# A change to a kernel

A Trainium2 kernel in raw Bass. Each change is traced through the code before it is run; then its result is given, and at the end why.

## The inputs

From the reference program:

~~~python
D_MODEL = 1024
BATCH = 1
SEQ = 1024
DEPTH = 1
DEC_BATCH = 8
DEC_SEQ = 16
PAST_LEN = 256
CHUNK = 64
N_HEADS_A = 16
HEAD_DIM = 64
D_ATT = N_HEADS_A * HEAD_DIM
D_RNN = D_MODEL
N_RNN_BLOCKS = 16
RNN_BLOCK = D_RNN // N_RNN_BLOCKS
CONV_WIDTH = 4
RGLRU_C = 8.0
N_GROUPS = 4
EXPERTS_PER_GROUP = 8
N_EXPERTS = N_GROUPS * EXPERTS_PER_GROUP
TOP_K = 2
D_EXPERT = 512
Q_BLOCK = 128
MOE_BLOCK = 128
FORGET_BIAS_INIT = 2.0
EPS = 1e-6
D_IN = 3 * D_ATT + N_HEADS_A + 2 * D_RNN
SPLITS = [D_ATT, 2 * D_ATT, 3 * D_ATT, 3 * D_ATT + N_HEADS_A, 3 * D_ATT + N_HEADS_A + D_RNN]
kernel_name = 'fox_rglru_hmoe_stream_step'
~~~

The reference program's inputs, by name, type and shape:

~~~text
x_prompt: float32 [1, 1024, 1024]
x_sample: float32 [8, 16, 1024]
cache_k: float32 [1, 8, 256, 16, 64]
cache_v: float32 [1, 8, 256, 16, 64]
cache_logf: float32 [1, 8, 256, 16]
state_conv: float32 [1, 8, 3, 1024]
state_h: float32 [1, 8, 1024]
c_prompt: float32 [1, 1024]
c_sample: float32 [8, 1024]
w_mod: float32 [1, 1024, 6144]
b_mod: float32 [1, 6144]
norm1: float32 [1, 1024]
w_in: float32 [1, 1024, 5136]
b_f: float32 [1, 16]
conv_w: float32 [1, 4, 1024]
conv_b: float32 [1, 1024]
w_r: float32 [1, 16, 64, 64]
b_r: float32 [1, 1024]
w_i: float32 [1, 16, 64, 64]
b_i: float32 [1, 1024]
rglru_lambda: float32 [1, 1024]
w_gate: float32 [1, 1024, 2048]
b_gate: float32 [1, 2048]
w_pa: float32 [1, 1024, 1024]
w_pb: float32 [1, 1024, 1024]
w_out: float32 [1, 1024, 1024]
norm2: float32 [1, 1024]
w_rg: float32 [1, 1024, 4]
b_rg: float32 [1, 4]
w_re: float32 [1, 1024, 32]
b_re: float32 [1, 32]
w1: float32 [1, 32, 1024, 512]
w3: float32 [1, 32, 1024, 512]
w2: float32 [1, 32, 512, 1024]
norm_f: float32 [1024]
~~~

## The kernel

This version passes the check below. Parts that the changes do not touch are left out, as marked.

~~~python
from contextlib import ExitStack
import concourse.bass as bass
from concourse import mybir
from concourse.alu_op_type import AluOpType as ALU
F32 = mybir.dt.float32
I32 = mybir.dt.int32
U32 = mybir.dt.uint32
F32R = mybir.dt.float32r
ACT = mybir.ActivationFunctionType
AX_X = mybir.AxisListType.X
P = 128
D = 1024
CH = D // P
SEQ = 1024
DB, DS = 8, 16
SMP = DB * DS
TOK = SEQ + SMP
NT = TOK // P
PT_ = SEQ // P
PAST = 256
LK = PAST + DS
H, HD = 16, 64
NC_ = DB + 1
G3 = 3
# ... lines 25 to 32 left out
BIG = 3.0e38
# ... lines 34 to 39 left out
        self.eng, self.sem, self.base, self.n = eng, sem, 0, 0
# ... lines 41 to 47 left out
def trunk(nc, a, o):
    (y_p, y_s, k_p, v_p, lf_p, cv_p, h_p, k_s, v_s, lf_s, cv_s, h_s) = o
    with ExitStack() as ctx:
        sems = {}
        def sem(name):
            if name not in sems:
                sems[name] = nc.alloc_semaphore(name=name)
            return sems[name]
# ... lines 56 to 62 left out
        def sb(name, shape, dt=F32):
# ... lines 64 to 70 left out
        WR = sb("weights", [P, 8192])
# ... lines 72 to 95 left out
        ident = sb("ident", [P, P])
# ... lines 97 to 100 left out
        cT = sb("cT", [P, CH, 32])
# ... lines 102 to 115 left out
        PS = ctx.enter_context(nc.psum_tensor("PS", [P, 8, 512], F32))
        def banks(b, n, parts=P):
            return PS[0:parts, b:b + n, :].rearrange("p b n -> p (b n)")
# ... lines 119 to 126 left out
        def spread(row, parts=P):
# ... lines 128 to 163 left out
        qb, kb = ([view(WR, 2048 + TOK * (2 * j + k), TOK) for j in range(2)] for k in range(2))
        sP = [[view(R4, 2 * D * k + (D - P * k) * hh, D - P * k) for hh in range(2)] for k in range(2)]
        Bt = [view(R4, 4 * D - 2 * P + 2 * D * j, 2, D) for j in range(2)]
        PTb = [[view(R4, 8 * D - 2 * P + 512 * hh, 512) for hh in range(2)], [view(R3, 8 * D + 512 * hh, 512) for hh in range(2)]]
        kst = view(mixtmp, 2 * P, NT, P)
        mod_v = [vtok[:, 4 * s:4 * s + 4, 0:512] for s in range(2)]
        mrow = [view(mixtmp, (2 + NT) * P + 1024 * (1 - k), 512) for k in range(2)]
        mn, ls, rl = small[:, 16:32], small[:, 32:48], small[:, 48:64]
# ... lines 172 to 225 left out
        def columns(whole, off, width=P):
# ... lines 227 to 230 left out
        def pieces(chunk, off, width):
            return view(R1, 0, CH, TOK)[:, chunk:chunk + D // width, off:off + width]
# ... lines 233 to 257 left out
        LAST = NT - 1
# ... lines 259 to 327 left out
        copy, tt, ts, stt = nc.vector.tensor_copy, nc.vector.tensor_tensor, nc.vector.tensor_scalar, nc.vector.scalar_tensor_tensor
        act, mm, tr = nc.scalar.activation, nc.tensor.matmul, nc.tensor.transpose
        def lo_of(eng, lo, x, hi):
            return eng.tensor_tensor(lo, x, hi.bitcast(F32), ALU.subtract)
        def product3(out, lh, ll, rh, rl, ready=None):
# ... lines 333 to 343 left out
        with nc.Block() as block:
            @block.sync
            def _(e):
# ... lines 347 to 414 left out
            def _(e):
# ... lines 416 to 424 left out
                for q in range(4):
                    rows_ = slice(32 * q, 32 * q + 32)
# ... lines 427 to 443 left out
            def _(e):
# ... lines 445 to 450 left out
                def rms_tile(t):
# ... lines 452 to 457 left out
                    act(rms[:, j:j + 1], ssq[:, j:j + 1], ACT.Sqrt, scale=1.0 / D, bias=eps).then_inc(sem("rms"), 1)
                def put_h(t):
                    e.wait_ge(sem("xn_T"), t + 1)
                    act(hTh[:, :, t * P:(t + 1) * P], banks(4 + 2 * (t % 2), 2).rearrange("p (c n) -> p c n", c=CH), ACT.Copy).then_inc(sem("h_hi"), 1)
# ... lines 462 to 474 left out
                act(B1[0], banks(4, 2), ACT.Copy).then_inc(sem("b1"), 1)
                e.wait_ge(sem("bc_s"), 1)
                act(B1[1], banks(0, 2), ACT.Copy).then_inc(sem("b1"), 1)
# ... lines 478 to 499 left out
                for n in range(G3):
                    e.wait_ge(sem("f_mm"), n + 1)
                    act(fz[:, n * NG:(n + 1) * NG], PS[0:H, 4 + n, 0:NG], ACT.Identity, bias=bf[:]).then_inc(sem("fz"), 1)
# ... lines 503 to 507 left out
                act(t8[:], t8[:], ACT.Exp, scale=-1.0).then_inc(sem("sp"), 1)
                e.wait_ge(sem("fa"), 1)
                act(fa, fa, ACT.Exp, scale=-1.0).then_inc(sem("fa"), 1)
                e.wait_ge(sem("sp"), 2)
                act(t8[:], t8[:], ACT.Ln, bias=ones[:, 0:1]).then_inc(sem("sp"), 1)
                e.wait_ge(sem("fa"), 2)
                act(fa, fa, ACT.Ln, bias=ones[0:H, 0:1]).then_inc(sem("fa"), 1)
                for q in range(NT + 1, 2 * NT, 2):
# ... lines 516 to 521 left out
                    if q == NT + 5:
                        e.wait_ge(sem("clf_ps"), 1)
                        act(Fs[:, :, 0:PAST], banks(4, 4, H).rearrange("p (b n) -> p b n", b=DB), ACT.Copy).then_inc(sem("Fs_old"), 1)
                for n in range(G3):
                    e.wait_ge(sem("q0_mm"), n + 1)
                    act(qb[0][:, n * NG:(n + 1) * NG], PS[:, 4 + n, 0:NG], ACT.Copy, scale=-(HD ** -0.5)).then_inc(sem("q0_ev"), 1)
            @block.vector
            def _(e):
# ... lines 530 to 533 left out
                copy(cT[:, :, 0:NC_], PS[:, 0, 0:CH * NC_].rearrange("p (c r) -> p c r", c=CH)).then_inc(sem("cT"), 1)
                nc.vector.memset(onesw, 1.0).then_inc(sem("onesw"), 1)
                def norm_tile(t):
# ... lines 537 to 541 left out
                    if t == 0 or t == PT_:
                        e.wait_ge(sem("b1"), k + 1)
                    e.wait_ge(sem("xn_scaled"), t + 1)
                    tt(xn[j], xn[j], B1[k], ALU.add).then_inc(sem("xn_made"), 1)
                def put_h(t):
                    cols = slice(t * P, (t + 1) * P)
                    e.wait_ge(sem("h_hi"), t + 1)
                    lo_of(nc.vector, hTl[:, :, cols], banks(4 + 2 * (t % 2), 2).rearrange("p (c n) -> p c n", c=CH), hTh[:, :, cols]).then_inc(sem("h_lo"), 1)
# ... lines 550 to 561 left out
                stt(out=A1[0], in0=banks(6, 2), scalar=1.0, in1=N1, op0=ALU.add, op1=ALU.mult).then_inc(sem("a1"), 1)
# ... lines 563 to 570 left out
                stt(out=A1[1], in0=banks(2, 2), scalar=1.0, in1=N1, op0=ALU.add, op1=ALU.mult).then_inc(sem("a1"), 1)
# ... lines 572 to 590 left out
                ts(lf, fz, 0.0, None, ALU.min).then_inc(sem("lf0"), 1)
# ... lines 592 to 601 left out
                ts(sp4, pT[:, :, R_LAM], -1.0, 0.0, ALU.mult, ALU.max).then_inc(sem("spd"), 1)
# ... lines 603 to 605 left out
                ts(sp8[:], sp4, -8.0, None, ALU.mult).then_inc(sem("spd"), 1)
                e.wait_ge(sem("spd"), 3)
                ts(sp4, sp4, 4.0, None, ALU.mult).then_inc(sem("sp4"), 1)
# ... lines 609 to 620 left out
                for n in range(G3):
                    e.wait_ge(sem("k0_mm"), n + 1)
                    copy(kb[0][:, n * NG:(n + 1) * NG], PS[:, n, 0:NG]).then_inc(sem("k0_ev"), 1)
            @block.tensor
            def _(e):
# ... lines 626 to 630 left out
                e.wait_ge(sem("cT"), 1)
# ... lines 632 to 638 left out
                for k, done in enumerate(("bc_p", "bc_s")):
                    for q in range(4):
                        rows_ = slice(32 * q, 32 * q + 32)
                        last = mm(PS[:, 4 * (1 - k) + q, :], sel[rows_, k, :], mrow0[rows_, :], start=True, stop=True)
                    last.then_inc(sem(done), 1)
                def turn_tile(t):
                    e.wait_ge(sem("xn_made"), t + 1)
                    if t < 2:
                        e.wait_ge(sem("a1" if t else "b1"), 1)
# ... lines 648 to 652 left out
                def v_product(q):
# ... lines 654 to 660 left out
                    else:
                        e.wait_ge(sem("b1" if q < 2 else "a1"), 2)
# ... lines 663 to 673 left out
                for c in range(CH):
                    last = tr(PS[:, 7, c * NR:(c + 1) * NR], prow[:, c * P:(c + 1) * P], ident[0:NR, 0:NR])
                last.then_inc(sem("pT_ps"), 1)
                e.wait_ge(sem("wf_lo"), 1)
                for n in range(G3):
                    cols = slice(n * NG, (n + 1) * NG)
                    product3(PS[:, 4 + n, 0:NG], lambda c: wfh[:, c, :], lambda c: wfl[:, c, :],
                             lambda c: hTh[:, c, cols], lambda c: hTl[:, c, cols]).then_inc(sem("f_mm"), 1)
                for q in range(NT, 2 * NT):
                    v_product(q)
                    if q == NT + 2:
                        e.wait_ge(sem("lf"), 1)
                        e.wait_ge(sem("pT"), 1)
                        for k in range(NT):
                            last = tr(PS[:, 7, CH * NR + k * H:CH * NR + (k + 1) * H], lf[:, k * P:(k + 1) * P], ident[0:H, 0:H])
                        last.then_inc(sem("lfT_ps"), 1)
                    if q == NT + 4:
# ... lines 691 to 693 left out
                        for b in range(DB):
                            for k in range(2):
                                last = tr(PS[0:H, 4 + b // 2, (b % 2) * PAST + k * P:(b % 2) * PAST + (k + 1) * P], clf[:, b, k, :], ident[:])
                        last.then_inc(sem("clf_ps"), 1)
                e.wait_ge(sem("Fs_old"), 1)
                for g in range(2 * G3):
                    keys, n = divmod(g, G3)
                    if n == 0:
                        e.wait_ge(sem("w0_lo"), keys + 1)
                    if g == G3:
                        e.wait_ge(sem("v_evA"), NT)
                        e.wait_ge(sem("v_evD"), NT)
                    wl, wh = (wkl, wkh) if keys else (wql, wqh)
                    cols = slice(n * NG, (n + 1) * NG)
                    product3(PS[:, n if keys else 4 + n, 0:NG], lambda c: wh[:, c, :], lambda c: wl[:, c, :],
                             lambda c: hTh[:, c, cols], lambda c: hTl[:, c, cols]).then_inc(sem("k0_mm" if keys else "q0_mm"), 1)
        clear_semaphores()
# ... lines 711 to 760 stand in the diff
            def _(e):
                def pair_weights(p, keys):
                    if p > 1:
                        e.wait_ge(sem("kg_mm" if keys else "qg_mm"), (p - 1) * G3)
                    e.dma_start(wk if keys else wq, w_in[:, :, p * P + (W_K if keys else W_Q):(p + 1) * P + (W_K if keys else W_Q)]).then_inc(sem("wk_in" if keys else "wq_in"), 16)
                def pair_sums(p):
                    if p >= 2:
                        for hh in range(2):
                            e.wait_ge(sem(f"ttr{hh}"), (p - 1) * PT_)
                    for hh in range(2):
                        e.dma_start(Bt[p % 2][:, hh, :], spread(F_d[2 * p + hh:2 * p + hh + 1, :])).then_inc(sem(f"Bt_in{p % 2}"), 16)
                def keys_out(p):
                    e.wait_ge(sem("ev0"), use[0]["k", p, 2] + 1)
                    e.wait_ge(sem("ev1"), use[1]["k", p, 1] + 1)
                    e.dma_start(k_p[0, 0].rearrange("(t p) h d -> p t (h d)", p=P)[:, :, p * P:(p + 1) * P], kst[:, 0:PT_, :]).then_inc(sem("k_out"), 16)
                    e.dma_start(k_s[0].rearrange("b t h d -> (b t) (h d)")[:, p * P:(p + 1) * P], kst[:, PT_, :]).then_inc(sem("k_out"), 16)
                def rows_out(p, k):
                    e.wait_ge(sem("ot_ev"), p * PT_ + 2 * k + 2)
# ... lines 779 to 795 left out
                def mod_weights(u):
                    if u >= 2:
                        e.wait_ge(sem("modv_mm"), u - 1)
                    group, c = 1 + u // CH, u % CH
                    e.dma_start(mod_v[u % 2], w_mod[:, c, 2 * D * group:2 * D * (group + 1)].rearrange("p (q n) -> p q n", q=4)).then_inc(sem(f"modv_w{u % 2}"), 16)
                for keys in (False, True):
                    pair_weights(1, keys)
                for p in range(CH):
# ... lines 804 to 824 left out
                    if p == CH - 1:
                        for hh in range(2):
                            e.wait_ge(sem(f"ttr{hh}"), GS)
# ... lines 828 to 835 left out
                    if p == CH - 2:
                        e.wait_ge(sem("kg_mm"), (CH - 1) * G3)
                        sample_keys(0)
                        for hh in range(2):
                            e.wait_ge(sem(f"ttr{hh}"), (CH - 1) * PT_)
# ... lines 841 to 855 left out
                def panels(m):
                    for k, (s, off) in enumerate((("xb_mm", W_X), ("gb_mm", W_G))):
                        if m is not None:
                            e.wait_ge(sem(s), m * 3)
                        e.dma_start(wx[k], w_in[:, :, bass.ds((0 if m is None else m) * P + off, P)]).then_inc(sem(f"wx_in{k}"), 16)
# ... lines 861 to 880 left out
                def panel_in(k):
# ... lines 882 to 891 left out
                    w, off = {"gate": (w_gate, D * q), "oa": (w_pa, 0), "ob": (w_pb, 0)}[kind]
                    e.dma_start(wm[mix_slot[k]], w[:, :, x % CH * P + off:(x % CH + 1) * P + off]).then_inc(sem(f"wm_in{mix_slot[k]}"), 16)
# ... lines 894 to 935 left out
            def _(e):
                def split_qk(p, keys):
                    e.wait_ge(sem("qk_hi"), p * 2 + keys - 1)
                    lo_of(e, wkl if keys else wql, wk if keys else wq, wkh if keys else wqh).then_inc(sem("qk_lo"), 1)
                def sample_part(p, keys):
                    if p:
                        e.wait_ge(sem("k_ev" if keys else "q_ev"), p * G3)
                    e.tensor_copy((kTs if keys else qTs)[:, p, :], (kb if keys else qb)[p % 2][:, SEQ:TOK]).then_inc(sem("qs_cp"), 1)
# ... lines 944 to 952 left out
                e.wait_ge(sem("ot_ev"), GS)
# ... lines 954 to 958 left out
                for b in range(DB):
# ... lines 960 to 964 left out
                    e.tensor_copy(qbd[j][0:HD, :, 0:DS], qTs[0:HD, :, cols]).then_inc(sem("qbd"), 1)
                    e.tensor_copy(qbd[j][HD:P, :, DS:2 * DS], qTs[HD:P, :, cols]).then_inc(sem("qbd"), 1)
# ... lines 967 to 1015 left out
                for n in range(G3):
                    with e.Fori(0, CH // 2 - (n == G3 - 1)) as i:
                        for j in range(2):
                            row_sum(n, i, j)
                row_sum(G3 - 1, CH // 2 - 1, 0)
            @block.scalar
            def _(e):
                count = e.alloc_register("count")
                def split_qk(p, keys):
                    e.wait_ge(sem("wk_in" if keys else "wq_in"), p * 16)
                    act(wkh if keys else wqh, wk if keys else wq, ACT.Copy).then_inc(sem("qk_hi"), 1)
                def put_q(p, n):
                    e.wait_ge(sem("qg_mm"), (p - 1) * G3 + n + 1)
# ... lines 1029 to 1055 stand in the diff
                exps(0, 0)
                put_keys_out(0)
# ... lines 1058 to 1082 stand in the diff
                    act(kcT[b % 2][:, 0:4, 0:PAST], banks(0, 2).rearrange("p (c n) -> p c n", c=4), ACT.Copy).then_inc(sem("kc_A"), 1)
                def exps(b, g):
                    q = 2 * (b % 2) + g
                    e.wait_ge(sem("s_ttr"), 2 * b + g + 1)
                    act(sS[b % 2][:, g, :], sS[b % 2][:, g, :], ACT.Exp, scale=-1.0, bias=mn[:, q:q + 1], accum_out=ls[:, q:q + 1]).then_inc(sem("s_exp"), 1)
                def put_probs(b, g):
                    e.wait_ge(sem("s_tp"), 2 * b + g + 1)
                    act(PTs[b % 2][:, g, :, :], PS[:, 6, 0:3 * P].rearrange("p (k n) -> p k n", k=3), ACT.Copy).then_inc(sem("s_ptA"), 1)
# ... lines 1091 to 1093 left out
                def put_o(b):
                    e.wait_ge(sem("ot2_mm"), b + 1)
                    act(oas[0:HD, :, b * DS:(b + 1) * DS], PS[0:HD, 7, 256:512].rearrange("p (c n) -> p c n", c=CH)[:, :, 0:DS], ACT.Copy).then_inc(sem("so_A"), 1)
# ... lines 1097 to 1099 left out
                exps(0, 0)
                exps(0, 1)
                for t in range(DB):
# ... lines 1103 to 1109 left out
                    if t + 1 < DB:
                        exps(t + 1, 0)
                    put_probs(t, 1)
                    if t + 1 < DB:
                        exps(t + 1, 1)
# ... lines 1115 to 1121 left out
                def gates(i, j):
                    m = i * 2 + j
                    e.wait_ge(sem("scan"), m)
                    for n in range(G3):
# ... lines 1126 to 1130 left out
                        act(rr[:, cols], PS[:, b, 0:NG], ACT.Sigmoid, bias=pT[:, bass.ds(m, 1), R_BR]).then_inc(sem("sig"), 1)
                        act(ii[:, cols], PS[:, b + 1, 0:NG], ACT.Sigmoid, bias=pT[:, bass.ds(m, 1), R_BI]).then_inc(sem("sig"), 1)
# ... lines 1133 to 1135 left out
                    act(Rr, rr, ACT.Exp, scale=sp8[:, bass.ds(m, 1)]).then_inc(sem("decay"), 1)
# ... lines 1137 to 1139 left out
                    act(rr, rr, ACT.Tanh, scale=sp4[:, bass.ds(m, 1)]).then_inc(sem("tanh"), 1)
# ... lines 1141 to 1177 left out
                def put_gate(k):
                    _, x, q = mix_order[k]
# ... lines 1180 to 1182 left out
                    act(sg[x % 4][q], PS[:, panel_bank(k), 0:NG], ACT.Sigmoid, bias=pT[:, x % CH, R_BG + q:R_BG + q + 1]).then_inc(sem("sg"), 1)
                def last_gates(n):
# ... lines 1185 to 1190 left out
                    act(rr[:, cols], PS[:, b, 0:NG], ACT.Sigmoid, bias=pT[:, CH - 1, R_BR:R_BR + 1]).then_inc(sem("sig"), 1)
                    act(ii[:, cols], PS[:, b + 1, 0:NG], ACT.Sigmoid, bias=pT[:, CH - 1, R_BI:R_BI + 1]).then_inc(sem("sig"), 1)
# ... lines 1193 to 1210 left out
                act(Rr, rr, ACT.Exp, scale=sp8[:, CH - 1:CH]).then_inc(sem("decay"), 1)
                e.wait_ge(sem("decay"), CH)
                act(rr, rr, ACT.Tanh, scale=sp4[:, CH - 1:CH]).then_inc(sem("tanh"), 1)
# ... lines 1214 to 1225 left out
                act(hrow, banks(6, 2, 36), ACT.Copy).then_inc(sem("hrow"), 1)
# ... lines 1227 to 1253 left out
                        act(mth[j], mt[j], ACT.Copy).then_inc(sem("mt_first_hi"), 1)
                e.wait_ge(sem("hc_out"), 64)
            @block.vector
            def _(e):
                count, count2 = e.alloc_register("count"), e.alloc_register("count2")
                def put_k(p, n):
                    e.wait_ge(sem("kg_mm"), (p - 1) * G3 + n + 1)
# ... lines 1261 to 1268 stand in the diff
                    p, r = step_of(g)
                    if r == PT_ - 1:
                        if p >= 2:
                            e.wait_ge(sem(f"Bt_in{p % 2}"), p // 2 * 32)
                    else:
                        for hh in range(2):
                            e.wait_ge(sem(f"ttr{hh}"), g)
                    diag = Bt[p % 2][:, :, r * P:(r + 1) * P]
# ... lines 1277 to 1293 stand in the diff
                        e.wait_ge(sem("k_out"), p * 32)
                    if c:
# ... lines 1296 to 1304 stand in the diff
                    e.wait_ge(sem(f"modv_b{k}"), 16)
                    e.wait_ge(sem("modv_mm"), u1)
                    if n:
                        e.wait_ge(sem("modv_row"), n)
                    tt(mrow[k], PS[:, bank, :], mrow[k], ALU.add).then_inc(sem("modv_row"), 1)
                mask(0)
                scores(0, 0)
                scores(0, 1)
                put_keys_out(0, 0)
                mask(1)
# ... lines 1315 to 1343 stand in the diff
                def mask_new(b):
                    e.wait_ge(sem(f"sB_in{b % 2}"), b // 2 * 16 + 16)
                    tt(Bs[b % 2][:, :, PAST:LK], Bs[b % 2][:, :, PAST:LK], causal16[:].rearrange("p (a n) -> p a n", a=1).broadcast_to([P, 2, DS]), ALU.add).then_inc(sem("s_mask"), 1)
                def scores(b, g):
                    q = 2 * (b % 2) + g
                    e.wait_ge(sem("s_mask"), b + 1)
                    e.wait_ge(sem("sqk"), 2 * b + g + 1)
                    nc.vector.tensor_tensor_reduce(out=sS[b % 2][:, g, :], in0=PS[:, 4 + g, 0:LK], in1=Bs[b % 2][:, g, :], scale=1.0, scalar=BIG,
                                                   op0=ALU.add, op1=ALU.min, accum_out=mn[:, q:q + 1]).then_inc(sem("s_ttr"), 1)
                def put_o(b):
                    e.wait_ge(sem("ot2_mm"), b + 1)
                    copy(oas[HD:P, :, b * DS:(b + 1) * DS], PS[HD:P, 7, 256:512].rearrange("p (c n) -> p c n", c=CH)[:, :, DS:2 * DS]).then_inc(sem("so_D"), 1)
                def norm(b, g):
                    q = 2 * (b % 2) + g
                    e.wait_ge(sem("s_exp"), 2 * b + g + 1)
                    nc.vector.reciprocal(rl[:, q:q + 1], ls[:, q:q + 1]).then_inc(sem("s_rl"), 1)
                    e.wait_ge(sem("s_rl"), 2 * b + g + 1)
                    ts(sS[b % 2][:, g, :], sS[b % 2][:, g, :], rl[:, q:q + 1], None, ALU.mult).then_inc(sem("s_pn"), 1)
                put_keys(0)
                mask_new(0)
                scores(0, 0)
                scores(0, 1)
                put_keys(1)
                mask_new(1)
                norm(0, 0)
                norm(0, 1)
                for t in range(DB):
# ... lines 1371 to 1374 left out
                    if t + 1 < DB:
                        scores(t + 1, 0)
                        scores(t + 1, 1)
# ... lines 1378 to 1401 left out
                def recur(i, j):
# ... lines 1403 to 1412 left out
                    b0 = ii[:, SEQ:TOK].rearrange("p (b t) -> p b t", b=DB)[:, :, 0]
# ... lines 1414 to 1441 left out
                def gated(k):
                    _, x, q = mix_order[k]
# ... lines 1444 to 1458 left out
                def split_ob(n):
                    cols = slice(n * NG, (n + 1) * NG)
# ... lines 1461 to 1484 left out
                        e.wait_ge(sem("wo0_hi"), c // 2 + 1)
                        lo_of(nc.vector, wol[0][:, c:c + 2, :], wo[0][:, c:c + 2, :], woh[0][:, c:c + 2, :]).then_inc(sem("wo0_lo"), 1)
                    if k in mt_first:
                        e.wait_ge(sem("mt_first_hi"), mt_first[k] + 1)
                        lo_of(nc.vector, mtl[mt_first[k]], mt[mt_first[k]], mth[mt_first[k]]).then_inc(sem("mt_first_lo"), 1)
                e.wait_ge(sem("mixp"), XS)
                e.wait_ge(sem("mixd1"), XS // 2)
# ... lines 1492 to 1514 stand in the diff
                def turn_keys(p, c):
                    hh = c % 2
                    free_bank(hh, "k", p, c)
# ... lines 1518 to 1543 stand in the diff
                        p, keys, q = 1 + group // (2 * G3), group % (2 * G3) // G3, group % G3
                        if c == 0:
                            if q == 0:
                                e.wait_ge(sem("qk_lo"), p * 2 + keys - 1)
                            if q:
                                e.wait_ge(sem("k_ev" if keys else "q_ev"), (p - 1) * G3 + q)
                            elif keys:
                                e.wait_ge(sem("q_ev"), p * G3)
                            elif p > 1:
                                e.wait_ge(sem("k_ev"), (p - 1) * G3)
                        wl, wh = (wkl, wkh) if keys else (wql, wqh)
                        cols = slice(q * NG, (q + 1) * NG)
                        mm(PS[:, 7, 0:NG], wh[:, c, :], hTl[:, c, cols], start=c == 0, stop=False)
                        mm(PS[:, 7, 0:NG], wl[:, c, :], hTh[:, c, cols], start=False, stop=False)
                        last = mm(PS[:, 7, 0:NG], wh[:, c, :], hTh[:, c, cols], start=False, stop=c == CH - 1)
# ... lines 1559 to 1600 stand in the diff
                    if b:
                        e.wait_ge(sem("kc_A"), b)
                        e.wait_ge(sem("kc_D"), b)
                    for c in range(CH):
                        for k in range(2):
                            o_ = (c % 2) * PAST + k * P
                            last = tr(PS[:, c // 2, o_:o_ + P], kc[b % 2][:, k, c * P:(c + 1) * P], ident[:])
                        if c in (3, 7):
                            last.then_inc(sem("kc_ps"), 1)
                def sample_scores(b):
# ... lines 1611 to 1613 left out
                    for g in range(2):
                        if b:
                            e.wait_ge(sem("s_ttr"), 2 * b + g - 1)
                        for q in range(4):
                            last = mm(PS[32 * q:32 * q + 32, 4 + g, 0:LK], qbd[b % 2][:, 4 * g + q, :], kcT[b % 2][:, 4 * g + q, :], start=True, stop=True)
                        last.then_inc(sem("sqk"), 1)
                def turn_sample_probs(b, g):
# ... lines 1621 to 1623 left out
                    for k in range(2):
                        tr(PS[:, 6, k * P:(k + 1) * P], sS[b % 2][:, g, k * P:(k + 1) * P], ident[:])
                    tr(PS[0:DS, 6, 2 * P:3 * P], sS[b % 2][:, g, PAST:LK], ident[:]).then_inc(sem("s_tp"), 1)
                def sample_products(b):
# ... lines 1628 to 1631 left out
                    for g in range(2):
                        e.wait_ge(sem("s_ptA"), 2 * b + g + 1)
                        for k in range(2):
                            for q in range(4):
                                c, qs = 4 * g + q, slice(q * 32, q * 32 + 32)
                                mm(PS[qs, 7, g * P:(g + 1) * P], PTs[b % 2][:, g, k, qs], vc[b % 2][:, k, c * P:(c + 1) * P], start=k == 0, stop=False)
# ... lines 1638 to 1660 left out
                def gates(i, j, n):
# ... lines 1662 to 1670 left out
                    last.then_inc(sem(f"ri_done{j}") if n == G3 - 1 else sem("ri_mm"), 1)
# ... lines 1672 to 1707 left out
                def panel(k):
# ... lines 1709 to 1713 left out
                    elif kind == "gate":
                        e.wait_ge(sem("xb_ev1"), 4 * (CH // 2))
                        e.wait_ge(sem("gb_ev1"), G3 * (CH // 2))
# ... lines 1717 to 1744 left out
        with nc.Block() as block:
            @block.sync
            def _(e):
# ... lines 1748 to 1752 left out
                for t in range(2, NT):
                    j, n = t % 2, t // 2
                    e.wait_ge(sem(f"out_mm{j}"), n)
                    if t == 2 * NG // P:
                        e.wait_ge(sem("mix_st0"), G3 * CH // 2 * 16)
# ... lines 1758 to 1775 left out
                e.wait_ge(sem("h2_made1"), PT_ // 2)
                load_units(slice(0, 1), 0, (0, 1))
                e.wait_ge(sem("out_mm0"), PT_ // 2 + 1)
                for b in range(DB):
                    e.dma_start(G2[1][b * DS:(b + 1) * DS], spread(mod_d[b + 1:b + 2, bass.ds(5 * D, D)], DS)).then_inc(sem("g2_in"), 16)
                e.wait_ge(sem("h2_made0"), PT_ // 2 + 2)
                load_units(slice(0, 1), 0, (2, 3))
                e.dma_start(G2[0], spread(mod_d[0:1, bass.ds(5 * D, D)])).then_inc(sem("g2_in"), 16)
                e.wait_ge(sem("lg_mm1"), PT_ // 2)
                e.wait_ge(sem("lg_mm0"), PT_ // 2 + 1)
# ... lines 1786 to 1812 left out
            def _(e):
# ... lines 1814 to 1821 left out
                e.memset(g8, -BIG).then_inc(sem("iotas"), 1)
# ... lines 1823 to 1842 left out
                e.wait_ge(sem("h2_out0"), 16 * (PT_ // 2 + 1))
                e.wait_ge(sem("h2_out1"), 16 * (PT_ // 2))
# ... lines 1845 to 1873 left out
                    e.wait_ge(sem("both"), t + 1)
# ... lines 1875 to 1879 left out
            def _(e):
# ... lines 1881 to 1894 left out
                def last_square(h):
# ... lines 1896 to 1898 left out
                    act(junk[:, 512 * h:512 * (h + 1)], x1b[:, LAST, 512 * h:512 * (h + 1)], ACT.Square,
                        accum_out=ssq[:, 0:1] if h else ssq_a).then_inc(sem("ss2_b" if h else "ss2_a"), 1)
# ... lines 1901 to 2002 left out
                def first(t):
                    if t:
                        e.wait_ge(sem("both"), t)
# ... lines 2006 to 2026 left out
            def _(e):
# ... lines 2028 to 2034 left out
                def resid(t):
                    j, n = t % 2, t // 2
                    row = x1b[:, t, :]
# ... lines 2038 to 2042 left out
                def norm(t):
                    j, n = t % 2, t // 2
                    e.wait_ge(sem(f"rms2{j}"), n + 1)
                    nc.vector.reciprocal(rst[:, j:j + 1], rms[:, j:j + 1]).then_inc(sem("h2n"), 1)
                    e.wait_ge(sem(f"pre{j}"), n + 1)
                    e.wait_ge(sem("h2n"), t + 1)
                    stt(out=cut(h2[j], B2[0]), in0=cut(h2[j], B2[0]), scalar=rst[:, j:j + 1], in1=B2[0], op0=ALU.mult, op1=ALU.add).then_inc(sem(f"h2_made{j}"), 1)
                def last_resid(h):
                    row = half_of(x1b[:, LAST, :], h)
# ... lines 2052 to 2277 left out
                    stt(out=acc[j], in0=y01[1][t], scalar=wts[:, 1, t:t + 1], in1=first_ps, op0=ALU.mult, op1=ALU.add).then_inc(sem("both"), 1)
# ... lines 2279 to 2291 left out
            def _(e):
# ... lines 2293 to 2491 left out
~~~

## The check

Each version is built for the chip and then run in the instruction-level simulator with its race detector on. The run must end, and the outputs must be finite and agree with the reference within bounds. A version can fail by a data race, a semaphore race, a deadlock, NaN or inf, wrong values, a read of memory that it has not written, or a refusal by the build. The simulator fills memory that was never written with NaN and refuses most reads of bytes that still belong to an earlier tile. The race detector takes semaphore waits and drains, with what follows from them, as order. Queue order serves between TensorE's matmuls and transposes, except in the row-tile case below; on another engine it does not order a compute instruction's write after an earlier compute instruction's read, whatever the distance. It also counts as data races, when nothing orders them, two engines on one PSUM bank and 32-partition quadrant, reads included; two matmuls from different row tiles of one tiling mode into one bank and quadrant; and two Pool instructions in which different Q7 cores both read or both write the same 16 partitions, the cores being counted from each operand's start partition. A wait on an engine's compute instruction covers its earlier compute instructions. Most reads of SBUF or PSUM bytes last written under another tensor's name are refused, padding included.

## Change 1, to the kernel above

~~~diff
--- before.py
+++ after.py
@@ -711,50 +711,68 @@
         GS = CH * PT_
         def step_of(g):
             return g // PT_, PT_ - 1 - g % PT_
-        def chunks(r):
-            return range(1 + (r >= 4))
+        STEPS = ((0,), (1,), (2,), (3,), (4, 5), (6, 7))
+        NS, PER_PAIR = len(STEPS) * CH, len(STEPS)
+        def pair_of(w):
+            return divmod(w, PER_PAIR)
+        def tiles(w):
+            p, s = pair_of(w)
+            return [p * PT_ + k for k in STEPS[s]]
+        def width(g):
+            return (step_of(g)[1] + 1) * P
+        def parts(w):
+            t = tiles(w)
+            if len(t) == 1:
+                return (t[0], 0, 4), (t[0], 4, step_of(t[0])[1] + 1)
+            return tuple((g, 0, step_of(g)[1] + 1) for g in t)
+        def probs_of(g, hh):
+            return sP[at_step[g] % 2][hh][:, off_p[g]:off_p[g] + width(g)]
+        at_step = {g: w for w in range(NS) for g in tiles(w)}
+        off_p = {g: width(tiles(w)[0]) * n for w in range(NS) for n, g in enumerate(tiles(w))}
+        off_s = {g: (512 if step_of(g)[1] == 2 else off) for g, off in off_p.items()}
         use = ({}, {})
         def use_bank(hh, *what):
             use[hh][what] = len(use[hh])
         for p in range(CH + 1):
             if p:
-                for g in range(PT_ * (p - 1), PT_ * p):
-                    if g % PT_ == PT_ - 1 and p < CH:
+                for w in range(PER_PAIR * (p - 1), PER_PAIR * p):
+                    if w % PER_PAIR == PER_PAIR - 1 and p < CH:
                         use_bank(0, "k", p, 0)
                         use_bank(1, "k", p, 1)
-                    for c in chunks(step_of(g)[1]):
-                        use_bank(0, "p", g, c)
-                        use_bank(1, "p", g, c)
+                    for c in range(2):
+                        use_bank(0, "p", w, c)
+                        use_bank(1, "p", w, c)
             else:
                 use_bank(0, "k", 0, 0)
                 use_bank(1, "k", 0, 1)
             if p < CH:
                 use_bank(0, "k", p, 2)
-        def pieces(g):
-            p, r = step_of(g)
-            if p == CH - 1 or (p == CH - 2 and r == 0):
+        def pieces(w):
+            p, s = pair_of(w)
+            if p == CH - 1 or (p == CH - 2 and s == PER_PAIR - 1):
                 return 0, 0, 0
-            if p == 0 and r == PT_ - 1:
+            if w == 0:
                 return 0, 0, 8
-            if r >= 4:
-                return 3, 1, 4
-            return ((2, 0, 2), (4, 0, 0), (3, 0, 3) if p == 0 else (2, 0, 2), (3, 0, 3) if p == 0 else (2, 0, 2))[r]
+            if s == 4:
+                return (4, 4, 0) if p else (8, 0, 8)
+            return 3, 1, 4
         ends = {}
         n_done = 0
-        for g in range(GS):
-            for where, n in zip("amb", pieces(g)):
+        for w in range(NS):
+            for where, n in zip("amb", pieces(w)):
                 groups = range(n_done // CH, (n_done + n) // CH)
-                ends[g, where] = [(1 + k // (2 * G3), k % (2 * G3) // G3, k % G3) for k in groups]
+                ends[w, where] = [(1 + k // (2 * G3), k % (2 * G3) // G3, k % G3) for k in groups]
                 n_done += n
         assert n_done == (CH - 1) * 2 * G3 * CH
         MOD_SETS = ((0, 4, 1, 0), (4, 8, 1, 0), (8, 16, 7, 1))
         mod_at = {}
         for p in (CH - 3, CH - 2):
-            u = 4 * (p - CH + 3)
-            g = p * PT_ + 4
-            mod_at[g, "m"], mod_at[g + 1, "m"], mod_at[g + 1, "b"], mod_at[g + 2, "m"] = range(u, u + 4)
-        for r in range(PT_):
-            mod_at[(CH - 1) * PT_ + r, "m"] = CH + r
+            u, w = 4 * (p - CH + 3), p * PER_PAIR + 4
+            mod_at[w, "s"], mod_at[w, "b"] = (u, u + 1), (u + 2, u + 3)
+        last_mods = ((8,), (9, 10), (11, 12), (13,), (14, 15))
+        for r, us in enumerate(last_mods):
+            w = (CH - 1) * PER_PAIR + r
+            mod_at[w, "m"], mod_at[w, "b"] = us[:1], us[1:]
         mod_done = {u1 - 1: n for n, (_, u1, _, _) in enumerate(MOD_SETS)}
         with nc.Block() as block:
             @block.sync
@@ -1029,27 +1047,28 @@
                     if p >= 2:
                         e.wait_ge(sem("qs_cp"), 2 * (p - 1))
                     act(qb[p % 2][:, n * NG:(n + 1) * NG], PS[:, 7, 0:NG], ACT.Copy, scale=-(HD ** -0.5)).then_inc(sem("q_ev"), 1)
-                def put_queries(g, where):
-                    for p, keys, n in ends[g, where]:
+                def put_queries(w, where):
+                    for p, keys, n in ends[w, where]:
                         if not keys:
                             put_q(p, n)
                 def exps(g, hh):
-                    u, n = 2 * (g % PT_) + hh, (step_of(g)[1] + 1) * P
+                    u, row = 2 * (g % PT_) + hh, probs_of(g, hh)
                     e.wait_ge(sem(f"ttr{hh}"), g + 1)
-                    act(sP[g % 2][hh][:, 0:n], sP[g % 2][hh][:, 0:n], ACT.Exp, scale=-1.0, bias=mn[:, u:u + 1], accum_out=ls[:, u:u + 1]).then_inc(sem(f"exp{hh}"), 1)
+                    act(row, row, ACT.Exp, scale=-1.0, bias=mn[:, u:u + 1], accum_out=ls[:, u:u + 1]).then_inc(sem(f"exp{hh}"), 1)
                 def put_keys_out(p):
                     e.wait_ge(sem("tp1"), use[1]["k", p, 1] + 1)
                     if p:
                         e.wait_ge(sem("k_out"), p * 32)
                     act(kst[:, 4:8, :], PS[:, 5, :].rearrange("p (t n) -> p t n", t=4), ACT.Copy).then_inc(sem("ev1"), 1)
-                def put_turned(g, c):
-                    m = min(step_of(g)[1] + 1 - 4 * c, 4) * P
-                    e.wait_ge(sem("tp1"), use[1]["p", g, c] + 1)
+                def put_turned(w, c):
+                    _, b0, b1 = parts(w)[c]
+                    m = (b1 - b0) * P
+                    e.wait_ge(sem("tp1"), use[1]["p", w, c] + 1)
                     act(PTb[c][1][:, 0:m], PS[:, 5, 0:m], ACT.Copy).then_inc(sem("ev1"), 1)
                 def put_out(g):
                     p, k = divmod(g, PT_)
                     s = k // 2 % 2
-                    e.wait_ge(sem("pv_mm"), g + 1)
+                    e.wait_ge(sem("pv_mm"), tiles(at_step[g])[-1] + 1)
                     if k % 2 == 0 and p * 2 + k // 4:
                         e.wait_ge(sem(f"oa_st{s}"), (p * 2 + k // 4) * 16)
                     act(ob[s][:, (1 - k % 2) * P:(2 - k % 2) * P], PS[:, 6, (g % 4) * P:(g % 4 + 1) * P], ACT.Copy).then_inc(sem("ot_ev"), 1)
@@ -1058,25 +1077,30 @@
                 exps(0, 1)
                 for keys in (False, True):
                     split_qk(1, keys)
-                for g in range(GS):
-                    p, r = step_of(g)
-                    if g + 1 < GS:
-                        exps(g + 1, 0)
-                    if r == 2 and p + 2 < CH:
+                for w in range(NS):
+                    p, s = pair_of(w)
+                    ahead = tiles(w + 1) if w + 1 < NS else []
+                    for g in ahead[:1]:
+                        exps(g, 0)
+                    if s == 4 and p + 2 < CH:
                         split_qk(p + 2, False)
-                    put_queries(g, "a")
-                    if r == 0 and p + 1 < CH:
+                    put_queries(w, "a")
+                    if s == PER_PAIR - 1 and p + 1 < CH:
                         put_keys_out(p + 1)
-                    put_turned(g, 0)
-                    put_queries(g, "m")
-                    if g + 1 < GS:
-                        exps(g + 1, 1)
-                    if r >= 4:
-                        put_turned(g, 1)
-                    put_queries(g, "b")
-                    if r == 7 and 1 <= p < CH - 1:
+                    put_turned(w, 0)
+                    put_queries(w, "m")
+                    for g in ahead[:1]:
+                        exps(g, 1)
+                    for g in ahead[1:]:
+                        exps(g, 0)
+                    put_turned(w, 1)
+                    for g in ahead[1:]:
+                        exps(g, 1)
+                    put_queries(w, "b")
+                    if s == 0 and 1 <= p < CH - 1:
                         split_qk(p + 1, True)
-                    put_out(g)
+                    for g in tiles(w):
+                        put_out(g)
                 e.wait_ge(sem("qs_cp"), CH * 2)
                 def put_keys(b):
                     e.wait_ge(sem("kc_ps"), 2 * b + 1)
@@ -1261,8 +1285,8 @@
                     if p >= 2:
                         e.wait_ge(sem("qs_cp"), 2 * (p - 1))
                     copy(kb[p % 2][:, n * NG:(n + 1) * NG], PS[:, 7, 0:NG]).then_inc(sem("k_ev"), 1)
-                def put_keys_new(g, where):
-                    for p, keys, n in ends[g, where]:
+                def put_keys_new(w, where):
+                    for p, keys, n in ends[w, where]:
                         if keys:
                             put_k(p, n)
                 def mask(g):
@@ -1277,17 +1301,19 @@
                     tt(diag, diag, causal[:].rearrange("p (a n) -> p a n", a=1).broadcast_to([P, 2, P]), ALU.add).then_inc(sem("mask"), 1)
                 def scores(g, hh):
                     p, r = step_of(g)
-                    u, n = 2 * (g % PT_) + hh, (r + 1) * P
+                    u, n = 2 * (g % PT_) + hh, width(g)
                     e.wait_ge(sem("mask"), g + 1)
-                    e.wait_ge(sem(f"s_mm{hh}"), g + 1)
-                    nc.vector.tensor_tensor_reduce(out=sP[g % 2][hh][:, 0:n], in0=banks(2 * hh, 2)[:, 0:n], in1=Bt[p % 2][:, hh, 0:n], scale=1.0, scalar=BIG,
+                    e.wait_ge(sem(f"s_mm{hh}"), g + (2 if r == 1 else 1))
+                    nc.vector.tensor_tensor_reduce(out=probs_of(g, hh), in0=banks(2 * hh, 2)[:, off_s[g]:off_s[g] + n], in1=Bt[p % 2][:, hh, 0:n], scale=1.0, scalar=BIG,
                                                    op0=ALU.add, op1=ALU.min, accum_out=mn[:, u:u + 1]).then_inc(sem(f"ttr{hh}"), 1)
+                recips = [0]
                 def norm(g, hh):
-                    u, n = 2 * (g % PT_) + hh, (step_of(g)[1] + 1) * P
+                    u, row = 2 * (g % PT_) + hh, probs_of(g, hh)
+                    recips[0] += 1
                     e.wait_ge(sem(f"exp{hh}"), g + 1)
                     nc.vector.reciprocal(rl[:, u:u + 1], ls[:, u:u + 1]).then_inc(sem("recip"), 1)
-                    e.wait_ge(sem("recip"), 2 * g + hh + 1)
-                    ts(sP[g % 2][hh][:, 0:n], sP[g % 2][hh][:, 0:n], rl[:, u:u + 1], None, ALU.mult).then_inc(sem(f"norm{hh}"), 1)
+                    e.wait_ge(sem("recip"), recips[0])
+                    ts(row, row, rl[:, u:u + 1], None, ALU.mult).then_inc(sem(f"norm{hh}"), 1)
                 def put_keys_out(p, c):
                     e.wait_ge(sem("tp0"), use[0]["k", p, c] + 1)
                     if p:
@@ -1296,9 +1322,10 @@
                         copy(kst[:, 8, :], PS[:, 4, 0:P]).then_inc(sem("ev0"), 1)
                     else:
                         copy(kst[:, 0:4, :], PS[:, 4, :].rearrange("p (t n) -> p t n", t=4)).then_inc(sem("ev0"), 1)
-                def put_turned(g, c):
-                    m = min(step_of(g)[1] + 1 - 4 * c, 4) * P
-                    e.wait_ge(sem("tp0"), use[0]["p", g, c] + 1)
+                def put_turned(w, c):
+                    _, b0, b1 = parts(w)[c]
+                    m = (b1 - b0) * P
+                    e.wait_ge(sem("tp0"), use[0]["p", w, c] + 1)
                     copy(PTb[c][0][:, 0:m], PS[:, 4, 0:m]).then_inc(sem("ev0"), 1)
                 def put_mod(n):
                     _, u1, bank, k = MOD_SETS[n]
@@ -1315,29 +1342,32 @@
                 put_keys_out(0, 2)
                 norm(0, 0)
                 norm(0, 1)
-                for g in range(GS):
-                    p, r = step_of(g)
-                    if g + 1 < GS:
-                        scores(g + 1, 0)
-                        scores(g + 1, 1)
-                    put_keys_new(g, "a")
-                    if r == 0 and p + 1 < CH:
+                for w in range(NS):
+                    p, s = pair_of(w)
+                    ahead = tiles(w + 1) if w + 1 < NS else []
+                    for n, g in enumerate(ahead):
+                        if n:
+                            mask(g)
+                        scores(g, 0)
+                        scores(g, 1)
+                    put_keys_new(w, "a")
+                    if s == PER_PAIR - 1 and p + 1 < CH:
                         put_keys_out(p + 1, 0)
-                    put_turned(g, 0)
-                    if g + 2 < GS:
-                        mask(g + 2)
-                    put_keys_new(g, "m")
-                    if g + 1 < GS:
-                        norm(g + 1, 0)
-                    if r >= 4:
-                        put_turned(g, 1)
-                    if r == 0 and p + 1 < CH:
+                    put_turned(w, 0)
+                    if w + 2 < NS:
+                        mask(tiles(w + 2)[0])
+                    put_keys_new(w, "m")
+                    for g in ahead:
+                        norm(g, 0)
+                    put_turned(w, 1)
+                    if s == PER_PAIR - 1 and p + 1 < CH:
                         put_keys_out(p + 1, 2)
-                    put_keys_new(g, "b")
-                    if g + 1 < GS:
-                        norm(g + 1, 1)
-                    if mod_at.get((g, "m")) in mod_done:
-                        put_mod(mod_done[mod_at[g, "m"]])
+                    put_keys_new(w, "b")
+                    for g in ahead:
+                        norm(g, 1)
+                    for u in mod_at.get((w, "b"), ()):
+                        if u in mod_done:
+                            put_mod(mod_done[u])
                 def put_keys(b):
                     e.wait_ge(sem("kc_ps"), 2 * b + 2)
                     copy(kcT[b % 2][:, 4:8, 0:PAST], banks(2, 2).rearrange("p (c n) -> p c n", c=4)).then_inc(sem("kc_D"), 1)
@@ -1492,23 +1522,25 @@
                 tt(tm[1][0], tm[1][0], tm[1][1], ALU.add).then_inc(sem("mix_last"), 1)
             @block.tensor
             def _(e):
-                def scores(g):
-                    p, r = step_of(g)
-                    j, n = p % 2, (r + 1) * P
-                    if r == PT_ - 1 and p:
+                def scores(w):
+                    p, s = pair_of(w)
+                    j, first = p % 2, tiles(w)[0]
+                    if s == 0 and p:
                         e.wait_ge(sem("q_ev"), p * G3)
                         e.wait_ge(sem("k_ev"), p * G3)
                         if p >= CH - 2:
                             e.wait_ge(sem("modv_row"), p - CH + 3)
-                    for c0 in range(0, n, 512):
-                        c1 = min(n, c0 + 512)
-                        for hh in range(2):
-                            rows_ = slice(hh * HD, (hh + 1) * HD)
-                            if g and c0 == 0:
-                                e.wait_ge(sem(f"ttr{hh}"), g)
-                            last = mm(PS[:, 2 * hh + c0 // 512, 0:c1 - c0], qb[j][rows_, r * P:(r + 1) * P], kb[j][rows_, c0:c1], start=True, stop=True)
-                            if c1 == n:
-                                last.then_inc(sem(f"s_mm{hh}"), 1)
+                    for g in tiles(w):
+                        r, n = step_of(g)[1], width(g)
+                        for c0 in range(0, n, 512):
+                            c1 = min(n, c0 + 512)
+                            for hh in range(2):
+                                rows_ = slice(hh * HD, (hh + 1) * HD)
+                                if g and g == first and c0 == 0:
+                                    e.wait_ge(sem(f"ttr{hh}"), g)
+                                last = mm(banks(2 * hh, 2)[:, off_s[g] + c0:off_s[g] + c1], qb[j][rows_, r * P:(r + 1) * P], kb[j][rows_, c0:c1], start=True, stop=True)
+                                if c1 == n:
+                                    last.then_inc(sem(f"s_mm{hh}"), 1)
                 def free_bank(hh, *what):
                     if use[hh][what]:
                         e.wait_ge(sem(f"ev{hh}"), use[hh][what])
@@ -1518,26 +1550,29 @@
                     for t in range(4 * c, min(4 * c + 4, NT)):
                         last = tr(PS[:, 4 + hh, (t % 4) * P:(t % 4 + 1) * P], kb[p % 2][:, t * P:(t + 1) * P], ident[:])
                     last.then_inc(sem(f"tp{hh}"), 1)
-                def turn_probs(g, c):
+                def turn_probs(w, c):
+                    g, b0, b1 = parts(w)[c]
                     for hh in range(2):
-                        free_bank(hh, "p", g, c)
-                        if c == 0:
+                        free_bank(hh, "p", w, c)
+                        if b0 == 0:
                             e.wait_ge(sem(f"norm{hh}"), g + 1)
-                        for b in range(4 * c, min(4 * c + 4, step_of(g)[1] + 1)):
-                            last = tr(PS[:, 4 + hh, (b % 4) * P:(b % 4 + 1) * P], sP[g % 2][hh][:, b * P:(b + 1) * P], ident[:])
+                        for b in range(b0, b1):
+                            last = tr(PS[:, 4 + hh, (b - b0) * P:(b - b0 + 1) * P], probs_of(g, hh)[:, b * P:(b + 1) * P], ident[:])
                         last.then_inc(sem(f"tp{hh}"), 1)
-                def values(g):
-                    p, r = step_of(g)
-                    if g >= 4:
-                        e.wait_ge(sem("ot_ev"), g - 3)
-                    for c in chunks(r):
+                def values(w):
+                    p = pair_of(w)[0]
+                    for c, (g, b0, b1) in enumerate(parts(w)):
+                        r = step_of(g)[1]
+                        if g >= 4 and b0 == 0:
+                            e.wait_ge(sem("ot_ev"), g - 3)
                         for hh in range(2):
-                            e.wait_ge(sem(f"ev{hh}"), use[hh]["p", g, c] + 1)
-                        for b in range(4 * c, min(4 * c + 4, r + 1)):
+                            e.wait_ge(sem(f"ev{hh}"), use[hh]["p", w, c] + 1)
+                        for b in range(b0, b1):
                             for hh in range(2):
                                 last = mm(PS[hh * HD:(hh + 1) * HD, 6, (g % 4) * P:(g % 4 + 1) * P], vtok[:, b, p * P + hh * HD:p * P + (hh + 1) * HD],
-                                          PTb[c][hh][:, (b % 4) * P:(b % 4 + 1) * P], start=b == 0, stop=b == r)
-                    last.then_inc(sem("pv_mm"), 1)
+                                          PTb[c][hh][:, (b - b0) * P:(b - b0 + 1) * P], start=b == 0, stop=b == r)
+                        if b1 == r + 1:
+                            last.then_inc(sem("pv_mm"), 1)
                 def project(first, n):
                     for k in range(first, first + n):
                         group, c = divmod(k, CH)
@@ -1559,42 +1594,40 @@
                         if c == CH - 1:
                             last.then_inc(sem("kg_mm" if keys else "qg_mm"), 1)
                     return first + n
-                def modulate(g, where):
-                    u = mod_at.get((g, where))
-                    if u is None:
-                        return
-                    u0, u1, bank, _ = next(x for x in MOD_SETS if u < x[1])
-                    if u == CH:
-                        e.wait_ge(sem("k_ev"), (CH - 1) * G3)
-                    elif u == u0:
-                        e.wait_ge(sem("ttr0"), g)
-                    e.wait_ge(sem(f"modv_w{u % 2}"), u // 2 * 16 + 16)
-                    for q in range(4):
-                        last = mm(PS[32 * q:32 * q + 32, bank, :], cT[:, u % CH, :], mod_v[u % 2][:, q, :], start=u == u0, stop=u == u1 - 1)
-                    last.then_inc(sem("modv_mm"), 1)
+                def modulate(w, where):
+                    for u in mod_at.get((w, where), ()):
+                        u0, u1, bank, _ = next(x for x in MOD_SETS if u < x[1])
+                        if u == CH:
+                            e.wait_ge(sem("k_ev"), (CH - 1) * G3)
+                        elif u == u0:
+                            e.wait_ge(sem("ttr0"), tiles(w + 1)[0])
+                        e.wait_ge(sem(f"modv_w{u % 2}"), u // 2 * 16 + 16)
+                        for q in range(4):
+                            last = mm(PS[32 * q:32 * q + 32, bank, :], cT[:, u % CH, :], mod_v[u % 2][:, q, :], start=u == u0, stop=u == u1 - 1)
+                        last.then_inc(sem("modv_mm"), 1)
                 done = 0
                 scores(0)
                 for c in range(G3):
                     turn_keys(0, c)
-                for g in range(GS):
-                    p, r = step_of(g)
-                    at_scores, at_turn, at_end = pieces(g)
-                    if g + 1 < GS:
-                        scores(g + 1)
+                for w in range(NS):
+                    p, s = pair_of(w)
+                    at_scores, at_turn, at_end = pieces(w)
+                    if w + 1 < NS:
+                        scores(w + 1)
+                    modulate(w, "s")
                     done = project(done, at_scores)
-                    if r == 0 and p + 1 < CH:
+                    if s == PER_PAIR - 1 and p + 1 < CH:
                         turn_keys(p + 1, 0)
                         turn_keys(p + 1, 1)
-                    turn_probs(g, 0)
+                    turn_probs(w, 0)
                     done = project(done, at_turn)
-                    modulate(g, "m")
-                    if r >= 4:
-                        turn_probs(g, 1)
-                    if r == 0 and p + 1 < CH:
+                    modulate(w, "m")
+                    turn_probs(w, 1)
+                    if s == PER_PAIR - 1 and p + 1 < CH:
                         turn_keys(p + 1, 2)
                     done = project(done, at_end)
-                    modulate(g, "b")
-                    values(g)
+                    modulate(w, "b")
+                    values(w)
                 e.wait_ge(sem("ot_ev"), GS)
                 def turn_cache(b):
                     e.wait_ge(sem(f"sk_in{b % 2}"), b // 2 * 16 + 16)
~~~

### Trace

1. Hunks in diff order.
- Shared helpers: `STEPS` merges tiles 4,5 and 6,7 of each pair. `use`, `pieces`, `ends`, `mod_at` are re-keyed by step `w`. `off_p` and `off_s` place the second tile in sP and in score banks 0-3.
- ScalarE: `exps`, `put_turned`, `put_out` and the main loop; sems exp, ev1, ot_ev; banks 5 and 6.
- VectorE helpers: `scores` waits `s_mm`, with `g + 2` for r == 1. `norm` counts through `recips`; `put_turned` uses bank 4.
- VectorE loop: masks per step, an extra `mask(g)`, `put_mod` at "b".
- TensorE: `scores`, `turn_probs`, `values`, `modulate`, loop; banks 0-7.

2. Does a merged step fit sP? `sP[k]` is 1024 wide for k=0 and 896 for k=1. `PER_PAIR` is 6, so the parity of w equals that of s. Widths are s0 1024, s1 896, s2 768, s3 640, s4 512+384=896 (parity 0), s5 256+128=384. All fit, and `off_p` is 512 for tile 5 and 256 for tile 7.

3. Do score matmuls stay in one bank? Tile 5 has `off_s` 512, so it lands in bank 2*hh+1, columns 0-383. Tiles 6 and 7 share bank 2*hh at 0-255 and 256-383. The second `start=True` clears written-bits and not data, as the Trainium skill's PSUM page says, and tile 6 accumulates nothing further. The hh halves are different row tiles but write banks 0/1 and 2/3, which are disjoint.

4. Could VectorE read bank 0 for tile 6 while TensorE writes tile 7 there? `s_mm{hh}` reaches g+2 only after tile 7, and `g + (2 if r == 1 else 1)` waits for that. For tile 4 against tile 5 the banks differ. The next step's write waits `ttr{hh}` at its first tile: step 5 waits 6, the following pair's first step waits 8. Tile 5's bank was read by then.

5. Mask order: is Bt changed before an earlier tile has read it? At w=3 VectorE runs scores(4), mask(5) (waits ttr 5), scores(5), then mask(6) (waits ttr 6). At w=4 it runs scores(6), mask(7), scores(7), mask(8). Mask counts stay in tile order, so `mask >= g + 1` means what it should. Mask(8) belongs to the other Bt buffer.

6. sP reuse: step w+1 overwrites what `turn_probs(w-1)` read. TensorE issues scores(w+1) after turn_probs(w-1), and matmuls complete in program order; ttr waits `s_mm`. This is ordered by a semaphore.

7. Counts of `pieces`. p=0: 8+8+8+8+16+8=56. p=1 to 5: 48 each, 240. p=6: 40. The total is 336 = 7*48, so the assert holds. At p=0 the sum after w=4 is 48, so pair 1 is projected before scores(6) waits `q_ev` 3 and `k_ev` 3. In a middle pair it begins at 8 and reaches 48 after s4, through (4,4,0), whose key group ends at "m".

8. Group 0 of pair p+2 now ends inside pair p at s5 "b" and writes qb[p%2]. Is qb still being read? ScalarE waits `qg_mm`, issued after every scores of pair p, and `qs_cp` covers the Pool copy. Its weights: `split_qk(p + 2, False)` at s4 waits `wq_in`, whose DMA waits `qg_mm` of pair p+1, complete by s2. `qk_lo` order 3, 4, 5 is kept.

9. Banks 4 and 5: TensorE order at s5 is keys 0, keys 1, probs c=0, probs c=1, keys 2. `use_bank` records the same order, and both evacuating engines follow it. Every step now has two parts, so c=1 is never skipped. Lengths are at most 512, the size of `PTb`. PTb rewriting waits `tp`, which follows values(w-1) on TensorE.

10. Bank 6: does ScalarE read tile 4's columns while TensorE writes tile 5's? `put_out` waits `pv_mm` for `tiles(...)[-1] + 1`, so both products are done. values(w+1) waits `ev1` from `put_turned(w+1, 0)`, which ScalarE issues after put_out(w). For tile 7 the wait is `ot_ev` 4, already met before the step, so no cycle arises.

11. Cycle check at w=3 with two tiles ahead. VectorE does both ttr pairs, then put_turned(3,0), then norm of tiles 4,5 at hh=0. ScalarE does exps(4,0), put_turned(3,0), exps(4,1), exps(5,0), so norm(5,0) is fed before put_turned(3,1). TensorE needs norm of tile 3 only, from the previous trip. exps(5,1) follows put_turned(3,1), and norm(5,1) is last on VectorE. It progresses. `recips` increments in emission order, so each `recip` wait is on its own reciprocal: 1, 2, then for tiles 4,5 at hh=0 two successive numbers.

12. Column reuse in `rl`: g+8's reciprocal waits its exp, whose chain runs through ttr, `s_mm` and a turn_probs that waited on norm(g). That is ordered.

13. Modulation: at w=34 and 40, u0 writes bank 1 after waiting `ttr0` at tiles(w+1)[0] = 8p+6, so tile 5's read of bank 1 is over. Step 5 uses banks 0 and 2 only. `put_mod` waits `modv_mm` 4 or 8, and scores(36) or (42) wait `modv_row` 1 or 2. The last set, 8+(9,10)+(11,12)+13+(14,15), goes to bank 7 after `k_ev` 21. u=15 falls at "b" of w=46, where put_mod(2) sits.

14. Sync queue: do DMAs arrive early enough? Fourth modulation weights are now needed before values of tiles 4,5, and Bt for the next pair at s4. `mod_weights(u)` waits only `modv_mm` u-1, and `pair_sums(p)` only ttr (p-1)*8. These are met in time. The call order relative to `rows_out` is in lines left out; a call behind `rows_out(p, 2)` would block, but no printed line shows that.

15. Names: `chunks` is gone, and every printed use has been replaced. `width`, `parts`, `tiles` are new local names; printed parameters with those names are unaffected. The values before line 711 that might use `NS` are left out.

16. Weighing: no printed line yields an unordered access, wrong offset or closed cycle. The riskiest new access is the shared bank 2*hh for tiles 6 and 7, closed by `g + (2 if r == 1 else 1)`. Bank 6 is closed by the `pv_mm` wait on the step's last tile. The remaining doubt is a deadlock through the unseen sync order. The forecast is a pass.

Verdict before the run: it passes the check (chance of passing: 76 in 100).

### Result

The version passed the check. It also gave the right result on a Trainium2 chip.

## Why change 1 passed

A near version failed with a data race:

~~~text
PsumBankConflict: PSUM bank conflict (core 0): DVE READ(PS) and the earlier PE WRITE(PS) both use PSUM bank 0, partitions 0-31, and nothing orders them: the earlier instruction is PE instruction #1033 and engine DVE is only synchronized with PE instructions through #1031.
Prior Instruction I-6499 :  PE Matmult out=[dt.float32@PS_set+256:[[4096, 128], [1, 128]]] in=[dt.float32@weights_set+3200:[[8192, 64], [1, 128]], dt.float32@weights_set+2048:[[8192, 64], [1, 128]]] start_tensor_calc=True stop_tensor_calc=True tile_size=(64, 128) tile_position=(0, 0)  update:S[s_mm0]++1
[cut]
~~~

From that version to this one:

~~~diff
--- before.py
+++ after.py
@@ -1069,5 +1069,5 @@
                     p, k = divmod(g, PT_)
                     s = k // 2 % 2
-                    e.wait_ge(sem("pv_mm"), g + 1)
+                    e.wait_ge(sem("pv_mm"), tiles(at_step[g])[-1] + 1)
                     if k % 2 == 0 and p * 2 + k // 4:
                         e.wait_ge(sem(f"oa_st{s}"), (p * 2 + k // 4) * 16)
@@ -1304,5 +1304,5 @@
                     u, n = 2 * (g % PT_) + hh, width(g)
                     e.wait_ge(sem("mask"), g + 1)
-                    e.wait_ge(sem(f"s_mm{hh}"), g + 1)
+                    e.wait_ge(sem(f"s_mm{hh}"), g + (2 if r == 1 else 1))
                     nc.vector.tensor_tensor_reduce(out=probs_of(g, hh), in0=banks(2 * hh, 2)[:, off_s[g]:off_s[g] + n], in1=Bt[p % 2][:, hh, 0:n], scale=1.0, scalar=BIG,
                                                    op0=ALU.add, op1=ALU.min, accum_out=mn[:, u:u + 1]).then_inc(sem(f"ttr{hh}"), 1)
~~~

The weakest place is tiles 6 and 7, which now share score bank `2 * hh`: columns 0-255 and 256-383. TensorE writes tile 7 directly after tile 6 and waits on `ttr` only when `g == first`, so VectorE must wait until both are written. `e.wait_ge(sem(f"s_mm{hh}"), g + (2 if r == 1 else 1))` makes that 8 for g = 6.

The near version waited `g + 1`, that is 7. Its message fits: the PE write goes to PS+256, 128 columns wide, in bank 0, and increments `s_mm0`. Its operands start at 2048 and 3200, which are `qb[0]` and `kb[0]` with r = 0, so it is tile 7 of an even pair, most likely pair 0. DVE knew PE only through #1031, while the write is #1033. The reader is likely `scores(6, 0)`; the message does not print it.

The deciding rule, in the check and on the skill's PSUM page, is that two engines may not touch one bank and quadrant unordered, even in different columns. Before the change, tile 7's matmul waited on `ttr` of tile 6.

The other differing line guards bank 6 likewise: `tiles(at_step[g])[-1] + 1` holds `put_out` of tile 4 until tile 5's products are done. With `g + 1` a conflict there is likely, but no run shows it separately.

The trace in hindsight. The forecast was right. Step 4 decided it: it named the shared bank of tiles 6 and 7 and the `g + 2` wait that closes it. Step 10 closed bank 6 for tiles 4 and 5 by the `pv_mm` wait. Recounted: 56 + 240 + 40 = 336 pieces, 48 after w = 4, widths 896 and 384 for the merged steps, and `ttr0` at 8p + 6 for bank 1. Step 14 rested on left-out lines, the order of calls on the sync queue, and step 15 left open names used before the change. The pass settles both for this version: nothing hung and the build found every name.

To carry over. When two tiles are merged into one step so that their matmuls follow each other without a wait, check, for every PSUM bank they share, that the other engine's read waits for the last write into the bank and not only for its own columns.
